# A change to a kernel

A Trainium2 kernel in Tile for eight cores. Each change is traced through the code before it is run; then its result is given, and at the end why.

## The reference

~~~python
import jax, jax.numpy as jnp
from jax import lax
import numpy as np
D_MODEL = 1024
BATCH = 1
SEQ = 1024
DEPTH = 1
CHUNK = 64
N_LEFT_CHUNKS = 8
HEAD_DIM = 64
N_HEADS_A = 8
N_HEADS_B = 8
WIDTH_A = N_HEADS_A * HEAD_DIM
WIDTH_B = N_HEADS_B * HEAD_DIM
MIX_WIDTH = WIDTH_A + WIDTH_B
MAX_REL = 128
Q_BLOCK = 128
D_FF = 2816
CONV_WIDTH = 3
EPS = 1e-6
NEG_INF = -1e30
kernel_name = "hybrid_chunked_stickbreaking_convffn"
def rmsnorm(x, g):
    xf = x.astype(jnp.float32)
    y = xf * lax.rsqrt(jnp.mean(xf * xf, axis=-1, keepdims=True) + EPS)
    return (y * g.astype(jnp.float32)).astype(x.dtype)
def chunked_attention(q, k, v, bias_table):
    B, S, H, D = q.shape
    nc = S // CHUNK
    band = (N_LEFT_CHUNKS + 1) * CHUNK
    qc = q.reshape(B, nc, CHUNK, H, D)
    def gather_band(t):
        tc = t.reshape(B, nc, CHUNK, H, D)
        tp = jnp.pad(tc, ((0, 0), (N_LEFT_CHUNKS, 0), (0, 0), (0, 0), (0, 0)))
        return jnp.concatenate([tp[:, j:j + nc] for j in range(N_LEFT_CHUNKS + 1)], axis=2)
    kb = gather_band(k)
    vb = gather_band(v)
    scores = jnp.einsum('bnqhd,bnkhd->bnhqk', qc, kb).astype(jnp.float32) * (D ** -0.5)
    qi = jnp.arange(CHUNK)
    kj = jnp.arange(band)
    dist = N_LEFT_CHUNKS * CHUNK + qi[:, None] - kj[None, :]
    rel_idx = jnp.clip(dist, -MAX_REL, MAX_REL) + MAX_REL
    bias = bias_table[:, rel_idx].astype(jnp.float32)
    key_chunk = jnp.arange(nc)[:, None] - N_LEFT_CHUNKS + (kj // CHUNK)[None, :]
    valid = key_chunk >= 0
    scores = jnp.where(valid[None, :, None, None, :], scores + bias[None, None], NEG_INF)
    p = jax.nn.softmax(scores, axis=-1).astype(v.dtype)
    o = jnp.einsum('bnhqk,bnkhd->bnqhd', p, vb)
    return o.reshape(B, S, H * D)
def stick_breaking_attention(q, k, v):
    B, S, H, D = q.shape
    scale = D ** -0.5
    outs = []
    for blk in range(S // Q_BLOCK):
        q0 = blk * Q_BLOCK
        kv_len = q0 + Q_BLOCK
        qb = q[:, q0:kv_len]
        kb = k[:, :kv_len]
        vb = v[:, :kv_len]
        z = jnp.einsum('bqhd,bkhd->bhqk', qb, kb).astype(jnp.float32) * scale
        t_idx = q0 + jnp.arange(Q_BLOCK)[:, None]
        s_idx = jnp.arange(kv_len)[None, :]
        causal = s_idx < t_idx
        log_beta = jax.nn.log_sigmoid(z)
        log_1m = jnp.where(causal, log_beta - z, 0.0)
        suffix = lax.cumsum(log_1m, axis=log_1m.ndim - 1, reverse=True) - log_1m
        a = jnp.where(causal, jnp.exp(log_beta + suffix), 0.0).astype(v.dtype)
        outs.append(jnp.einsum('bhqk,bkhd->bqhd', a, vb))
    o = jnp.concatenate(outs, axis=1)
    return o.reshape(B, S, H * D)
def conv_gated_mlp(h, w_ffn_in, conv_w, conv_b, w_ffn_out):
    u = h @ w_ffn_in
    c = u.shape[-1]
    u = lax.conv_general_dilated(
        u, conv_w[:, None, :], window_strides=(1,), padding=[(CONV_WIDTH - 1, 0)],
        dimension_numbers=('NWC', 'WIO', 'NWC'), feature_group_count=c) + conv_b
    gate, val = jnp.split(u, 2, axis=-1)
    return (jax.nn.silu(gate) * val) @ w_ffn_out
def setup_float32(seed: int = 0) -> dict:
    key = jax.random.key(0)
    ks = jax.random.split(key, 16)
    f32 = jnp.float32
    x = jax.random.normal(ks[0], (BATCH, SEQ, D_MODEL), f32)
    norm1_g = 1.0 + 0.02 * jax.random.normal(ks[1], (DEPTH, D_MODEL), f32)
    w_in = jax.random.normal(ks[2], (DEPTH, D_MODEL, 3 * MIX_WIDTH), f32) * D_MODEL ** -0.5
    rel_bias = 0.1 * jax.random.normal(ks[3], (DEPTH, N_HEADS_A, 2 * MAX_REL + 1), f32)
    norm_a_g = 1.0 + 0.02 * jax.random.normal(ks[4], (DEPTH, WIDTH_A), f32)
    norm_b_g = 1.0 + 0.02 * jax.random.normal(ks[5], (DEPTH, WIDTH_B), f32)
    w_out = jax.random.normal(ks[6], (DEPTH, MIX_WIDTH, D_MODEL), f32) * MIX_WIDTH ** -0.5
    norm2_g = 1.0 + 0.02 * jax.random.normal(ks[7], (DEPTH, D_MODEL), f32)
    w_ffn_in = jax.random.normal(ks[8], (DEPTH, D_MODEL, 2 * D_FF), f32) * D_MODEL ** -0.5
    conv_w = jax.random.normal(ks[9], (DEPTH, CONV_WIDTH, 2 * D_FF), f32) * CONV_WIDTH ** -0.5
    conv_b = 0.01 * jax.random.normal(ks[10], (DEPTH, 2 * D_FF), f32)
    w_ffn_out = jax.random.normal(ks[11], (DEPTH, D_FF, D_MODEL), f32) * D_FF ** -0.5
    final_g = 1.0 + 0.02 * jax.random.normal(ks[12], (D_MODEL,), f32)
    return {"x": x, "norm1_g": norm1_g, "w_in": w_in, "rel_bias": rel_bias,
            "norm_a_g": norm_a_g, "norm_b_g": norm_b_g, "w_out": w_out,
            "norm2_g": norm2_g, "w_ffn_in": w_ffn_in, "conv_w": conv_w,
            "conv_b": conv_b, "w_ffn_out": w_ffn_out, "final_g": final_g}
def reference_float32(x, norm1_g, w_in, rel_bias, norm_a_g, norm_b_g, w_out,
              norm2_g, w_ffn_in, conv_w, conv_b, w_ffn_out, final_g):
    B, S, _ = x.shape
    for l in range(DEPTH):
        h = rmsnorm(x, norm1_g[l])
        proj = h @ w_in[l]
        qa, ka, va, qb, kb, vb = jnp.split(
            proj, [WIDTH_A, 2 * WIDTH_A, 3 * WIDTH_A,
                   3 * WIDTH_A + WIDTH_B, 3 * WIDTH_A + 2 * WIDTH_B], axis=-1)
        to_heads = lambda t, nh: t.reshape(B, S, nh, HEAD_DIM)
        ya = chunked_attention(to_heads(qa, N_HEADS_A), to_heads(ka, N_HEADS_A),
                               to_heads(va, N_HEADS_A), rel_bias[l])
        yb = stick_breaking_attention(to_heads(qb, N_HEADS_B), to_heads(kb, N_HEADS_B),
                                      to_heads(vb, N_HEADS_B))
        mixed = jnp.concatenate([rmsnorm(ya, norm_a_g[l]), rmsnorm(yb, norm_b_g[l])], axis=-1)
        x = x + mixed @ w_out[l]
        x = x + conv_gated_mlp(rmsnorm(x, norm2_g[l]), w_ffn_in[l], conv_w[l], conv_b[l], w_ffn_out[l])
    return rmsnorm(x, final_g)
_drawn_inputs = setup_float32
def setup_float32(seed=0):
    import zlib
    import numpy as np
    out = dict(_drawn_inputs(seed))
    spreads = {}
    factors = {'norm_a_g': 5.319, 'norm_b_g': 5.129, 'norm2_g': 5.023, 'conv_b': 8.0, 'final_g': 2.887}
    for name, (base, spread) in spreads.items():
        noise = np.random.default_rng([zlib.crc32(name.encode()), seed]).standard_normal(out[name].shape)
        drawn = base * np.exp(spread * noise) if base else spread * noise
        out[name] = __import__('jax').numpy.asarray(drawn.astype(out[name].dtype))
    for name, factor in factors.items():
        out[name] = (out[name] * factor).astype(out[name].dtype)
    return out
def setup_inputs():
    return {k: jnp.asarray(v).astype(jnp.bfloat16) for k, v in setup_float32(0).items()}
def reference(**inputs):
    out = reference_float32(**{k: v.astype(jnp.float32) for k, v in inputs.items()})
    return jax.tree.map(lambda v: v.astype(jnp.bfloat16), out)
~~~

## The kernel

This version passes the check below.

~~~python
from contextlib import ExitStack
import numpy as np
import ml_dtypes
import concourse.bass as bass
from concourse import mybir, replica_groups
from concourse.libnrt import PhysicalAddress
G8 = [list(range(8))]
BF = mybir.dt.bfloat16
F16 = mybir.dt.float16
F32 = mybir.dt.float32
AF = mybir.ActivationFunctionType
OP = mybir.AluOpType
AX = mybir.AxisListType
EPS = 1e-6
NEG = -1e30
DEPTH = 3
ENG = {mybir.EngineType.PE, mybir.EngineType.Activation, mybir.EngineType.DVE, mybir.EngineType.Pool}
CORD = list(range(22))
GROUPS = [(0, 4), (4, 4), (8, 4), (12, 4), (16, 4), (20, 2)]
def input_shard_spec():
    ax = ("core_a", "core_b", "hbm")
    return {"rel_bias": (None, ax, None), "x": (None, ax, None)}
def _const_table():
    i = np.arange(128)
    eye = np.eye(128, dtype=np.float32)
    anti = eye[::-1]
    mincl = np.where(i[:, None] >= i[None, :], -1.0, 0.0)
    nones = -np.ones((128, 128))
    negm = np.where(i[:, None] >= i[None, :], NEG, 0.0)
    ind = np.zeros((128, 3))
    ind[:64, 0] = 1.0
    ind[64:, 1] = 1.0
    ind[:, 2] = 1.0
    return np.concatenate([eye, anti, mincl, nones, negm, ind], axis=1).astype(ml_dtypes.bfloat16)
def kernel(tc, ins, outs):
    nc = tc.nc
    x, out = ins["x"], outs[0]
    ctab = nc.inline_tensor(_const_table(), name="ctab")
    ftab_np = np.ones((8, 66), np.float32)
    ftab_np[0, 0:2] = 0.0
    ftab = nc.inline_tensor(ftab_np, name="ftab")
    relrow = nc.dram_tensor("relrow", [1, 768], BF)
    with (
        tc.sbuf_pool(name="sb", bufs=1) as sb,
        tc.sbuf_pool(name="wk", bufs=2) as wk,
        tc.sbuf_pool(name="w1", bufs=1) as w1,
        tc.sbuf_pool(name="w3", bufs=4) as w3,
        tc.sbuf_pool(name="w3b", bufs=3) as w3b,
        tc.psum_pool(name="pbig", bufs=2) as pbig,
        tc.psum_pool(name="pmm", bufs=2) as pmm,
        tc.psum_pool(name="pone", bufs=1) as pone,
    ):
        def T(name, shape, dt=BF):
            return sb.tile(shape, dt, name=name)
        def big():
            return pbig.tile([128, 2, 512], F32, name="big")
        def mm():
            return pmm.tile([128, 512], F32, name="mm")
        def one(name):
            return pone.tile([128, 512], F32, name=name)
        wfo = T("wfo", [128, 22, 1024])
        wfi = T("wfi", [128, 8, 2, 2816])
        wo = T("wo", [128, 8, 1024])
        ar = T("ar", [128, 8192])
        cst = T("cst", [128, 643])
        eye, anti, mincl = cst[:, 0:128], cst[:, 128:256], cst[:, 256:384]
        nones, negm = cst[:, 384:512], cst[:, 512:640]
        ind, onec = cst[:, 640:642], cst[:, 642:643]
        hall = wfo[:, 0:8, :].rearrange("p r (k s) -> p r k s", k=8)
        wqk = wfo[:, 16:18, :].rearrange("p a b -> p (a b)").rearrange("p (k j e) -> p k j e", k=8, j=4)
        wvv = wfo[:, 18, :].rearrange("p (k j e) -> p k j e", k=8, j=2)
        xs, xn = wfo[:, 19, :], wfo[:, 20, :]
        Lt = [
            wfo[:, 8 + 2 * h : 10 + 4 * h, :].rearrange("p a b -> p (a b)").bitcast(F16).rearrange("p (j q) -> p j q", q=512)
            for h in range(2)
        ]
        gflat = wfo[:, 14:16, :].rearrange("p a b -> p (a b)").bitcast(F16)
        Gb = [gflat[:, 512 * i : 512 * i + 512] for i in range(3)]
        band = wfo[:, 21, 0:640]
        qA, qB, kT = ar[:, 0:1024], ar[:, 1024:2048], ar[:, 2048:3072]
        v4 = ar[:, 3072:5120].rearrange("p (t e) -> p t e", t=8)
        Pb = [ar[:, 5120 + 640 * i : 5760 + 640 * i].bitcast(F16) for i in range(3)]
        PTb = [w.bitcast(F16).rearrange("p (b q) -> p b q", q=128) for w in (ar[:, 7040:7680], wfo[:, 20, 0:640])]
        gath = ar[:].rearrange("p (r f) -> p r f", r=8)
        yall = [T(f"yall{h}", [128, 8, 66]) for h in range(2)]
        r1all = T("r1all", [128, 8], F32)
        r1b = wfo[:, 14:16, :].rearrange("p a b -> p (a b)").bitcast(F32).rearrange("p (t s) -> p t s", t=8)
        shared = [hall, yall[0][:], yall[1][:], gath, r1all[:], r1b]
        def gate(dma, other):
            tc.add_manual_dep(
                dma.ins, other.ins.name,
                mybir.DependencyInfo(mybir.DependencyClass.Sync, mybir.DependencyReason.DATA), reason="pacing",
            )
        nc.scalar.dma_start(out=xs, in_=x[0])
        pid = nc.partition_id()
        nc.scalar.dma_start(out=cst[:, 0:128], in_=ctab[:, 0:128])
        prow1 = T("prow1", [8, 128])
        nc.scalar.dma_start(out=prow1[:], in_=ins["norm1_g"][0].rearrange("(k p) -> k p", p=128))
        trow = wfo[0:1, 11, 0:257]
        wv_ = ins["w_in"][0].rearrange("(k p) (j h e) -> h p k j e", p=128, j=6, h=8)
        def ldw(j):
            n = (0, 2, 4, 1, 3, 5)[j]
            dst = wqk[:, :, n, :] if n < 4 else wvv[:, :, n - 4, :]
            return nc.sync.dma_start(out=dst, in_=wv_[bass.ds(pid, 1)][0, :, :, j])
        for j in (0, 3, 1, 4):
            ldw(j)
        nc.sync.dma_start(out=trow, in_=ins["rel_bias"][0])
        nc.sync.dma_start(out=cst[:, 128:643], in_=ctab[:, 128:643])
        prow2 = T("prow2", [24, 128])
        xr = [T(f"xr{h}", [128, 8, 66]) for h in range(2)]
        flag = T("flag", [66, 1], F32)
        cwr = T("cwr", [44, 4, 128])
        def late_loads(after):
            for j in (2, 5):
                gate(ldw(j), after)
            nc.sync.dma_start(out=prow2[0:8, :], in_=ins["norm2_g"][0].rearrange("(k p) -> k p", p=128))
            nc.sync.dma_start(out=prow2[8:16, :], in_=ins["final_g"].rearrange("(k p) -> k p", p=128))
            nc.sync.dma_start(out=prow2[16:24, 0:64], in_=ins["norm_a_g"][0].rearrange("(k p) -> k p", p=64))
            nc.sync.dma_start(out=prow2[16:24, 64:128], in_=ins["norm_b_g"][0].rearrange("(k p) -> k p", p=64))
            nc.sync.dma_start(out=flag[:], in_=ftab[:].rearrange("r (p o) -> r p o", o=1)[bass.ds(pid, 1)][0])
            nc.sync.dma_start(out=cwr[:, 0:3, :], in_=ins["conv_w"][0].rearrange("t (c p) -> c t p", p=128))
            nc.sync.dma_start(out=cwr[:, 3, :], in_=ins["conv_b"][0].rearrange("(c p) -> c p", p=128))
        hist = []
        def paced(**kw):
            d = nc.sync.dma_start(**kw)
            if len(hist) >= DEPTH:
                gate(d, hist[-DEPTH])
            hist.append(d)
        wov = ins["w_out"][0].rearrange("(a c e) f -> a e c f", a=2, c=8)
        wfv = ins["w_ffn_in"][0].rearrange("(k p) (g c) -> g p k c", p=128, g=2)
        wfov = ins["w_ffn_out"][0].rearrange("(c p) f -> p c f", p=128)
        def load_mid(after):
            hist.extend([after] * DEPTH)
            for a in range(2):
                for c in (0, 4):
                    paced(out=wo[64 * a : 64 * a + 64, c : c + 4, :], in_=wov[a, :, c : c + 4])
            for c0, G in GROUPS:
                for c in range(c0, c0 + G, 2):
                    for g in range(2):
                        paced(out=wfi[:, :, g, 128 * c : 128 * c + 256], in_=wfv[g, :, :, 128 * c : 128 * c + 256])
        def load_wfo(*cc):
            for c0 in cc:
                paced(out=wfo[:, c0 : c0 + 2, :], in_=wfov[:, c0 : c0 + 2])
        wz = wfo[:, 10, 0:512]
        nc.vector.memset(wz, 0.0)
        zt = T("zt", [128, 128])
        nc.vector.memset(zt[:], 0.0)
        mhalf = T("mhalf", [128, 2], F32)
        nc.vector.memset(mhalf[:], -0.5)
        ones = T("ones", [128, 128], F32)
        nc.gpsimd.memset(ones[:], 1.0)
        rev = wfo[0:1, 12, 0:768]
        nc.gpsimd.memset(rev, 0.0)
        nc.gpsimd.tensor_copy(rev[:, 0:511], trow[:, 256:257].to_broadcast([1, 511]))
        nc.gpsimd.tensor_copy(rev[:, 511:767], trow[:, 256:0:-1])
        nc.vector.memset(qA[64:128, :], 0.0)
        eyef = T("eyef", [128, 128], F32)
        nc.vector.tensor_copy(eyef[:], eye)
        eye16 = T("eye16", [128, 128], F16)
        nc.vector.tensor_copy(eye16[:], eye)
        def rstd(dst, ssum, mul, p0, p1, n=1):
            ms = wk.tile([128, 2], F32, name="ms")
            nc.vector.tensor_scalar(ms[p0:p1, 0:n], ssum, mul, EPS, op0=OP.mult, op1=OP.add)
            nc.gpsimd.tensor_tensor(dst, ms[p0:p1, 0:n], mhalf[p0:p1, 0:n], op=OP.pow)
        with tc.collective(replica_groups=G8, shared_outs=shared, sems=10) as cc, ExitStack() as sched:
            sched.enter_context(tc.manual_schedule(engines=ENG))
            sems = list(cc.sems)
            def send(dst, src, **kw):
                s = sems.pop(0)
                inc = cc.remote_dma_broadcast_einops(dst, src, remote_sem=s, **kw)
                cc.wait_inc(s, inc, acquire=[dst])
            wm = mm()
            def warm(n):
                for i in range(n):
                    nc.tensor.matmul(wm[:], wz[:, 0:128], wz, start=True, stop=True)
            warm(5)
            xj = wfo[:, 9, :]
            ss1, r1, ms1 = T("ss1", [128, 1], F32), T("r1", [128, 1], F32), T("ms1", [128, 1], F32)
            nc.scalar.activation(xj, xs, AF.Square, accum_out=ss1[:])
            tp = one("yp")[:].bitcast(BF)
            for k in range(8):
                nc.tensor.transpose(tp[:, 128 * k : 128 * k + 128], xs[:, 128 * k : 128 * k + 128], eye)
            hT = wfo[:, 13, :].rearrange("p (k s) -> p k s", k=8)
            def piece(a):
                s2 = slice(256 * a, 256 * a + 256)
                nc.vector.tensor_copy(wfo[:, 13, s2], tp[:, s2])
                send(hall[:, :, 2 * a : 2 * a + 2, :], hT[:, 2 * a : 2 * a + 2, :], repeat="R p k f -> S p R k f")
            piece(0)
            piece(1)
            nc.vector.tensor_scalar(ms1[:], ss1[:], 1.0 / 1024, EPS, op0=OP.mult, op1=OP.add)
            nc.gpsimd.tensor_tensor(r1[:], ms1[:], mhalf[:, 0:1], op=OP.pow)
            send(r1all[:], r1[:], repeat="R p f -> S p (R f)")
            piece(2)
            piece(3)
            dg, r1o = T("dg", [128, 128], F32), T("r1o", [128, 128], F32)
            nc.vector.tensor_scalar(dg[:], eyef[:], r1[:], None, op0=OP.mult)
            tpa = one("tp")[:].bitcast(BF)
            nc.tensor.transpose(tpa[:, 0:8], prow1[:], eye[0:8, 0:8])
            gp = T("gp", [128, 8, 2])
            nc.vector.tensor_copy(gp[:], tpa[:, 0:8].unsqueeze(2).to_broadcast([128, 8, 2]))
            def fold(w, n):
                w = w.rearrange("p k j e -> p k (j e)").rearrange("p k (a b) -> p k a b", b=2)
                nc.vector.tensor_tensor(w, w, gp[:].unsqueeze(2).to_broadcast([128, 8, n, 2]), op=OP.mult)
            nc.scalar.dma_start(out=relrow[:], in_=rev)
            nc.scalar.dma_start(out=band, in_=bass.AP(relrow, 0, [[1, 128], [1, 640]]))
            fold(wqk, 128)
            nc.vector.memset(qB[0:64, :], 0.0)
            nc.gpsimd.memset(v4[:, :, 64:192], 0.0)
            nc.gpsimd.memset(ar[64:128, 7680:8192], 0.0)
            warm(5)
            rp = one("tp")
            nc.tensor.matmul(rp[:, 0:128], ones[:], dg[:], start=True, stop=True)
            nc.scalar.activation(r1o[:], rp[:, 0:128], AF.Copy)
            send(r1b, r1o[:], repeat="R p f -> S p R f")
            r1f = r1b.rearrange("p t s -> p (t s)")
            dum = T("dum", [128, 1], F32)
            nc.scalar.activation(dum[:], ss1[:], AF.Softplus)
            warm(4)
            qk = [big(), big()]
            for a in range(4):
                for h in range(2):
                    for j in range(2):
                        for k in (2 * a, 2 * a + 1):
                            last = nc.tensor.matmul(
                                qk[h][:, j, :], wqk[:, k, 2 * j : 2 * j + 2, :].rearrange("p a e -> p (a e)"),
                                hall[:, 4 * h : 4 * h + 4, k, :], start=k == 0, stop=k == 7,
                            )
                        if a == 0 and h == 0 and j == 0:
                            late_loads(last)
                        if a == 2 and h == 0 and j == 0:
                            load_mid(last)
                if a == 1:
                    fold(wvv, 64)
            nc.vector.memset(wfo[64:128, 21, 576:640], NEG)
            nc.vector.memset(wfo[0:64, 21, 0:64], NEG)
            def evac_qk(h):
                c = slice(512 * h, 512 * h + 512)
                nc.vector.tensor_tensor(kT[:, c], qk[h][:, 1, :], r1f[:, c], op=OP.mult)
                evac_q(h, qB, slice(64, 128))
            def evac_q(h, dst, p):
                c = slice(512 * h, 512 * h + 512)
                nc.vector.scalar_tensor_tensor(dst[p, c], qk[h][p, 0, :], 0.125, r1f[p, c], op0=OP.mult, op1=OP.mult)
            def lo(h, j):
                return max(0, 128 * j - 512 * h)
            def zmm(ps, h, j, stop):
                l0 = lo(h, j)
                diag = j >= 4 * h
                nc.tensor.matmul(
                    ps[:, l0:512], kT[:, 128 * j : 128 * j + 128],
                    qB[:, 512 * h + l0 : 512 * h + 512], start=True, stop=stop and not diag,
                )
                if diag:
                    nc.tensor.matmul(ps[:, l0 : l0 + 128], eye, negm, start=False, stop=stop)
            def softplus(h, j):
                l0 = lo(h, j)
                ps = mm()
                zmm(ps, h, j, True)
                nc.scalar.activation(Lt[h][:, j, l0:512], ps[:, l0:512], AF.Softplus)
            fe = [T("fe", [66, 66], F32)[:], eyef[0:66, 0:66]]
            gT = T("gT", [128, 24])
            gyp = T("gyp", [128, 8, 2])
            cw = T("cw", [128, 4, 44])
            cbg = T("cbg", [128, 22], F32)
            wp = T("wp", [128, 4, 44, 2])
            def gains():
                tpb = one("tp")[:].bitcast(BF)
                nc.tensor.transpose(tpb[:, 0:24], prow2[:], eye[0:24, 0:24])
                for c in range(4):
                    nc.tensor.transpose(tpb[:, 32 + 44 * c : 76 + 44 * c], cwr[:, c, :], eye[0:44, 0:44])
                nc.vector.tensor_copy(gT[:], tpb[:, 0:24])
                nc.vector.tensor_copy(cw[:], tpb[:, 32:208].rearrange("p (t c) -> p t c", t=4))
                nc.vector.tensor_copy(cbg[:], cw[:, 3, 0:22])
                nc.gpsimd.tensor_copy(gyp[:], gT[:, 16:24].unsqueeze(2).to_broadcast([128, 8, 2]))
                for tap in range(4):
                    for g in range(2):
                        w = wp[:, tap, 0:40, :].rearrange("p (n g c) b -> p n g c b", g=2, c=4)
                        nc.gpsimd.tensor_copy(
                            w[:, :, g], cw[:, tap, 22 * g : 22 * g + 20].rearrange("p (n c) -> p n c", c=4)
                            .unsqueeze(3).to_broadcast([128, 5, 4, 2]),
                        )
                        nc.gpsimd.tensor_copy(
                            wp[:, tap, 40 + 2 * g : 42 + 2 * g, :],
                            cw[:, tap, 22 * g + 20 : 22 * g + 22].unsqueeze(2).to_broadcast([128, 2, 2]),
                        )
                hv = wfo[:, 0:8, :].rearrange("p t (k b s) -> p t b k s", k=8, b=2)
                for h in range(2):
                    for g, rows, dst in (((pid + 7) & 7 if h == 0 else pid + 7, slice(62, 64), slice(0, 2)),
                                         (pid + 8 * h, slice(0, 64), slice(2, 66))):
                        tt = nc.s_assert_within(
                            g >> 1, 0, 7, skip_runtime_bounds_check_because="the partition id is below 8, so g is below 16"
                        )
                        nc.gpsimd.tensor_copy(
                            xr[h][:, :, dst], hv[:, bass.ds(tt, 1), bass.ds(g & 1, 1), :, rows][:, 0, 0]
                        )
                nc.gpsimd.tensor_scalar(fe[0], eyef[0:66, 0:66], flag[:], None, op0=OP.mult)
            def vmm(h, tl):
                for k in range(8):
                    nc.tensor.matmul(
                        pv[h][:, 128 * tl : 128 * tl + 128], hall[:, 4 * h + tl, k, :],
                        wvv[:, k, :, :].rearrange("p a e -> p (a e)"), start=k == 0, stop=k == 7,
                    )
            def evac_v(h):
                src = pv[h][:].rearrange("p (t e) -> p t e", t=4)
                t = slice(4 * h, 4 * h + 4)
                rb = r1all[:, t].unsqueeze(2).to_broadcast([128, 4, 64])
                nc.vector.tensor_tensor(v4[:, t, 0:64], src[:, :, 0:64], rb, op=OP.mult)
                nc.vector.tensor_tensor(v4[:, t, 192:256], src[:, :, 64:128], rb, op=OP.mult)
            evac_qk(0)
            gains()
            evac_qk(1)
            pv = [one("yp"), one("tp")]
            for tl in range(4):
                vmm(0, tl)
            evac_v(0)
            seq = [(0, 3), (0, 2), (0, 1), (0, 0)] + [(1, j) for j in range(7, -1, -1)]
            for i, (h, j) in enumerate(seq):
                softplus(h, j)
                if i in (3, 5, 7, 9):
                    vmm(1, (i - 3) // 2)
                if i < 2:
                    evac_q(i, qA, slice(0, 64))
            evac_v(1)
            ysrc = [T(f"ysrc{h}", [128, 8, 66]) for h in range(2)]
            nc.vector.memset(ysrc[0][:, 0, 0:2], 0.0)
            yps = {}
            def open_y(h):
                yps[h] = one("yp")
                nc.tensor.matmul(yps[h][:], zt[:], qA[:, 0:512], start=True, stop=False)
            sA_, rs_ = {}, {}
            def span(t):
                kb0 = max(0, t - 4)
                return kb0, 128 * (t - kb0 + 1)
            def a_score(t):
                kb0, W = span(t)
                sA = sA_[t] = big()[:].rearrange("p a b -> p (a b)")
                for c0 in range(0, W, 512):
                    c1 = min(W, c0 + 512)
                    nc.tensor.matmul(sA[:, c0:c1], anti, band[:, 640 - W + c0 : 640 - W + c1], start=True, stop=False)
                    nc.tensor.matmul(
                        sA[:, c0:c1], qA[:, 128 * t : 128 * t + 128],
                        kT[:, 128 * kb0 + c0 : 128 * kb0 + c1], start=False, stop=True,
                    )
            def a_exp(t):
                kb0, W = span(t)
                sA = sA_[t]
                nm = wk.tile([128, 1], F32, name="nm")
                nc.vector.tensor_reduce(nm[:], sA[:, 0:W], axis=AX.X, op=OP.max, negate=True)
                rs = rs_[t] = wk.tile([128, 1], F32, name="rs")
                nc.scalar.activation(Pb[t % 3][:, 0:W], sA[:, 0:W], AF.Exp, bias=nm[:], accum_out=rs[:])
            def a_norm(t):
                kb0, W = span(t)
                P = Pb[t % 3]
                ri = wk.tile([128, 1], F32, name="ri")
                nc.vector.reciprocal(ri[:], rs_[t][:])
                nc.vector.tensor_scalar(P[:, 0:W], P[:, 0:W], ri[:], None, op0=OP.mult)
            def a_tr(t):
                kb0, W = span(t)
                nb = W // 128
                tp = one("tp")[:].bitcast(F16).rearrange("p (b q) -> p b q", q=128)
                for b in range(nb):
                    nc.tensor.transpose(tp[:, b, :], Pb[t % 3][:, 128 * b : 128 * b + 128], eye16[:])
                nc.vector.tensor_copy(PTb[t % 2][:, 0:nb, :], tp[:, 0:nb, :])
            def a_pv(t):
                kb0, W = span(t)
                tl = t % 4
                for b in range(W // 128):
                    nc.tensor.matmul(
                        yps[t // 4][:, 128 * tl : 128 * tl + 128], v4[:, kb0 + b, 0:128], PTb[t % 2][:, b, :],
                        start=False, stop=t == 3 and b == W // 128 - 1,
                    )
            def b_blk(h, j):
                l0, l1 = lo(h, j), lo(h, j + 1)
                last = j == 4 * h + 3
                G = Gb[j % 3]
                ps = mm()
                zmm(ps, h, j, False)
                nc.tensor.matmul(ps[:, l0:512], mincl, Lt[h][:, j, l0:512], start=False, stop=last)
                if not last:
                    nc.tensor.matmul(ps[:, l1:512], nones, G[:, l1:512], start=False, stop=True)
                nc.scalar.activation(Lt[h][:, j, l0:512], ps[:, l0:512], AF.Exp)
            def b_sum(h, j):
                l0, l1 = lo(h, j), lo(h, j + 1)
                G, Gn = Gb[j % 3], Gb[(j - 1) % 3]
                if j == 0:
                    return
                if j >= 4 * h:
                    nc.gpsimd.tensor_copy(Gn[:, l0 : l0 + 128], Lt[h][:, j, l0 : l0 + 128])
                if l1 < 512:
                    nc.gpsimd.tensor_tensor(Gn[:, l1:512], Lt[h][:, j, l1:512], G[:, l1:512], op=OP.add)
            def b_pv(h, j, stop):
                l0 = lo(h, j)
                nc.tensor.matmul(yps[h][:, l0:512], v4[:, j, 128:256], Lt[h][:, j, l0:512], start=False, stop=stop)
            def y_out(h):
                yv = yps[h][:].rearrange("f (s p) -> f s p", s=8)
                if h == 0:
                    nc.vector.tensor_copy(ysrc[0][:, :, 2:66], yv)
                    nc.vector.tensor_copy(ysrc[0][:, 1:8, 0:2], yv[:, 0:7, 62:64])
                    nc.vector.tensor_copy(ysrc[1][:, 0, 0:2], yv[:, 7, 62:64])
                else:
                    nc.scalar.activation(ysrc[1][:, :, 2:66], yv, AF.Copy)
                    nc.scalar.activation(ysrc[1][:, 1:8, 0:2], yv[:, 0:7, 62:64], AF.Copy)
                send(yall[h][:], ysrc[h][:], rearrange="R p S f -> S p R f")
            x2T = [T(f"x2T{h}", [128, 8, 66], F32) for h in range(2)]
            h2T = [T(f"h2T{h}", [128, 8, 66]) for h in range(2)]
            S = {}
            def spread(key, src):
                rbx = S[key] = w1.tile([66, 128], F32, name="rbx")
                n = src.shape[1]
                nc.vector.tensor_copy(
                    rbx[:].rearrange("p (a b) -> p a b", a=n), src.unsqueeze(2).to_broadcast([66, n, 128 // n])
                )
            def bcast66(key, rhs):
                bc = mm()
                nc.tensor.matmul(bc[:, 0:66], S[key][:], rhs, start=True, stop=True)
                return bc[:, 0:66].unsqueeze(1).to_broadcast([128, 8, 66])
            def wo_1(h):
                ya = yall[h]
                sq = w1.tile([128, 8, 66], BF, name="sq")
                nc.vector.tensor_tensor(sq[:], ya[:], ya[:], op=OP.mult)
                S["sq", h] = sq
                yg = S["yg", h] = w1.tile([128, 8, 66], BF, name="yg")
                nc.vector.tensor_tensor(
                    yg[:].rearrange("p c (a b) -> p c a b", b=2), ya[:].rearrange("p c (a b) -> p c a b", b=2),
                    gyp[:].unsqueeze(2).to_broadcast([128, 8, 33, 2]), op=OP.mult,
                )
            def wo_1b(h):
                st = mm()
                sq = S["sq", h]
                for c in range(8):
                    nc.tensor.matmul(st[0:66, 0:2], sq[:, c, :], ind, start=c == 0, stop=c == 7)
                rab = S["rab", h] = wk.tile([66, 2], F32, name="rab")
                rstd(rab[:], st[0:66, 0:2], 1.0 / 512, 0, 66, 2)
            def wo_2a(h):
                spread(("rbx", h), S["rab", h][:])
            def wo_2(h):
                bc = bcast66(("rbx", h), eyef[0:66, 0:66])
                yn = S["yn", h] = w1.tile([128, 8, 66], BF, name="yn")
                nc.vector.tensor_tensor(yn[:], S["yg", h][:], bc, op=OP.mult)
            def wo_3(h, part):
                xp, yn = mm(), S["yn", h]
                S["xp", h, part] = xp
                for kb in range(4 * part, 4 * part + 4):
                    o = xp[:, 66 * (kb % 4) : 66 * (kb % 4) + 66]
                    f = slice(128 * kb, 128 * kb + 128)
                    nc.tensor.matmul(o, eye, xr[h][:, kb, :], start=True, stop=False)
                    for c in range(8):
                        nc.tensor.matmul(o, wo[:, c, f], yn[:, c, :], start=False, stop=c == 7)
            def wo_4(h, part):
                k = slice(4 * part, 4 * part + 4)
                xv = S["xp", h, part][:, 0:264].rearrange("p (k s) -> p k s", k=4)
                if part == 0:
                    S["sq", h] = w1.tile([128, 8, 66], BF, name="sq")
                    S["x2g", h] = w1.tile([128, 8, 66], BF, name="yg")
                nc.vector.tensor_tensor(
                    S["x2g", h][:, k, :], xv, gT[:, k].unsqueeze(2).to_broadcast([128, 4, 66]), op=OP.mult
                )
                nc.scalar.activation(S["sq", h][:, k, :], xv, AF.Square)
                nc.scalar.activation(x2T[h][:, k, :], xv, AF.Copy)
            def wo_4b(h):
                st = mm()
                sq = S["sq", h]
                for k in range(8):
                    nc.tensor.matmul(st[0:66, 0:1], sq[:, k, :], onec, start=k == 0, stop=k == 7)
                r2 = S["r2", h] = wk.tile([66, 1], F32, name="r2")
                rstd(r2[:], st[0:66, 0:1], 1.0 / 1024, 0, 66)
            r2b = T("r2b", [128, 66])
            def wo_5a(h):
                spread(("rbx2", h), S["r2", h][:])
            def wo_5(h):
                bc = bcast66(("rbx2", h), fe[h])
                if h == 0:
                    nc.vector.tensor_copy(r2b[:], bc[:, 0, :])
                nc.vector.tensor_tensor(h2T[h][:], S["x2g", h][:], bc, op=OP.mult)
            gv = [T(f"gv{h}", [128, 22, 64]) for h in range(2)]
            def f_mm(h, n, u0=0, u1=8):
                c0, G = GROUPS[n]
                raw = h == 0 and n < 2
                rhs = S["x2g", h] if raw else h2T[h]
                if u0 == 0:
                    S["ps", h, n] = big()
                ps = S["ps", h, n]
                for u in range(u0, min(u1, 2 * G)):
                    g, c = u // G, u % G
                    f = slice(128 * (c0 + c), 128 * (c0 + c) + 128)
                    for k in range(8):
                        nc.tensor.matmul(
                            ps[:, g, 66 * c : 66 * c + 66], wfi[:, k, g, f], rhs[:, k, :],
                            start=k == 0, stop=k == 7,
                        )
            def f_cv(h, n):
                c0, G = GROUPS[n]
                raw = h == 0 and n < 2
                ps = S["ps", h, n]
                u = w3b.tile([128, 8, 66], BF, name="u")[:, 0 : 2 * G, :]
                uv = u.rearrange("p (g c) s -> p g (c s)", g=2)
                if raw:
                    nc.vector.tensor_tensor(
                        u.rearrange("p (g c) s -> p g c s", g=2),
                        ps[:, :, 0 : 66 * G].rearrange("p g (c s) -> p g c s", c=G),
                        r2b[:].unsqueeze(1).unsqueeze(1).to_broadcast([128, 2, G, 66]), op=OP.mult,
                    )
                else:
                    nc.scalar.activation(uv, ps[:, :, 0 : 66 * G], AF.Copy)
                wb = lambda i: wp[:, i, 2 * c0 : 2 * c0 + 2 * G, :].unsqueeze(2).to_broadcast([128, 2 * G, 32, 2])
                pr = lambda t: t.rearrange("p c (a b) -> p c a b", b=2)
                m = [(w3, w3b, wk)[i].tile([128, 8, 64], BF, name=f"m{i}")[:, 0 : 2 * G, :] for i in range(3)]
                nc.gpsimd.tensor_tensor(pr(m[1]), pr(u[:, :, 1:65]), wb(1), op=OP.mult)
                mv = m[1][:, G : 2 * G, :]
                bv = wp[:, 3, 2 * c0 + G : 2 * c0 + 2 * G, :].unsqueeze(2).to_broadcast([128, G, 32, 2])
                nc.gpsimd.tensor_tensor(pr(mv), pr(mv), bv, op=OP.add)
                for i in (0, 2):
                    nc.vector.tensor_tensor(pr(m[i]), pr(u[:, :, i : i + 64]), wb(i), op=OP.mult)
                nc.vector.tensor_tensor(m[0], m[0], m[2], op=OP.add)
                S["m", h, n] = m
            def f_act(h, n):
                c0, G = GROUPS[n]
                m = S["m", h, n]
                nc.vector.tensor_tensor(m[0], m[0], m[1], op=OP.add)
            def f_silu(h, n):
                c0, G = GROUPS[n]
                m = S["m", h, n]
                sg = S["sg", h, n] = wk.tile([128, 4, 64], BF, name="sg")[:, 0:G, :]
                for c in range(G):
                    nc.scalar.activation(sg[:, c, :], m[0][:, c, :], AF.Silu, bias=cbg[:, c0 + c : c0 + c + 1])
            def f_mul(h, n):
                c0, G = GROUPS[n]
                m, sg = S["m", h, n], S["sg", h, n]
                nc.vector.tensor_tensor(gv[h][:, c0 : c0 + G, :], sg, m[0][:, G : 2 * G, :], op=OP.mult)
            fin = wo[:, 0, :]
            po_ = {}
            def f_out(h, n0, n1):
                if n0 == 0:
                    if h == 0:
                        t = one("yp")
                        po_[h] = [t[:, 0:256], t[:, 256:512]]
                        nc.tensor.matmul(t[:], eyef[:], x2T[h][:, :, 2:66], start=True, stop=False)
                    else:
                        po_[h] = [one(nm)[:, 0:256] for nm in ("yp", "tp")]
                        for i in range(2):
                            nc.tensor.matmul(
                                po_[h][i], eyef[:], x2T[h][:, 4 * i : 4 * i + 4, 2:66], start=True, stop=False
                            )
                for n in range(n0, n1):
                    c = CORD[n]
                    for ft in range(8):
                        nc.tensor.matmul(
                            po_[h][ft // 4][:, 64 * (ft % 4) : 64 * (ft % 4) + 64],
                            wfo[:, c, 128 * ft : 128 * ft + 128], gv[h][:, c, :],
                            start=False, stop=n == 21 and (ft == 7 or h == 1 and ft == 3),
                        )
            def fin_1(h):
                pv = [p.rearrange("p (k s) -> p k s", k=4) for p in po_[h]]
                sq = S["sq3", h] = wo[:, 1, 512 * h : 512 * h + 512].rearrange("p (k s) -> p k s", k=8)
                x3g = S["x3g", h] = wo[:, 2, 512 * h : 512 * h + 512].rearrange("p (k s) -> p k s", k=8)
                kk = [slice(0, 4), slice(4, 8)]
                for i in range(2):
                    nc.scalar.activation(sq[:, kk[i]], pv[i], AF.Square)
                    nc.vector.tensor_tensor(
                        x3g[:, kk[1 - i]], pv[1 - i],
                        gT[:, 12 - 4 * i : 16 - 4 * i].unsqueeze(2).to_broadcast([128, 4, 64]), op=OP.mult,
                    )
            def fin_2(h):
                a, b = 64 * h, 64 * h + 64
                sq, x3g = S["sq3", h], S["x3g", h]
                st = big()[:, 0, :] if h else mm()
                for k in range(8):
                    nc.tensor.matmul(st[a:b, 0:1], sq[:, k, :], onec, start=k == 0, stop=k == 7)
                r3 = wk.tile([128, 1], F32, name="r3")
                rstd(r3[a:b], st[a:b, 0:1], 1.0 / 1024, a, b)
                if h:
                    tps = [mm()[:].bitcast(BF), mm()[:].bitcast(BF)]
                else:
                    tps = [mm()[:].bitcast(BF), one("tp")[:].bitcast(BF)]
                for k in (4, 5, 6, 7, 0, 1, 2, 3):
                    i, o = (0, k) if k < 5 else (1, k - 5)
                    nc.tensor.transpose(tps[i][a:b, 128 * o : 128 * o + 128], x3g[:, k, :], eye)
                nc.vector.tensor_scalar(fin[a:b, 0:640], tps[0][a:b, 0:640], r3[a:b], None, op0=OP.mult)
                nc.scalar.activation(fin[a:b, 640:1024], tps[1][a:b, 0:384], AF.Copy, scale=r3[a:b])
                if h == 1:
                    return
                send(gath[a:b], fin[a:b, :], repeat="R p f -> S p R f")
                for i in range(2):
                    rr = slice(512 * h + 256 * i, 512 * h + 256 * i + 256)
                    nc.sync.dma_start(
                        out=out[0, rr].rearrange("(r p) f -> p r f", r=4), in_=gath[a:b, 4 * i : 4 * i + 4, :]
                    )
            load_wfo(0, 2, 4, 6)
            slots = [(0, 0, 3), (1, 0, 2), (2, 0, 1), (3, 0, 0), (4, 1, 7), (5, 1, 6), (6, 1, 5), (7, 1, 4)]
            slots += [(None, 1, 3), (None, 1, 2), (None, 1, 1), (None, 1, 0)]
            N = len(slots)
            tile_at = {i: s[0] for i, s in enumerate(slots) if s[0] is not None}
            open_y(0)
            b_sum(*slots[0][1:])
            for i in range(N + 2):
                if i == 9:
                    wo_1(0)
                if i == 11:
                    wo_2a(0)
                if i in tile_at:
                    a_score(tile_at[i])
                    a_exp(tile_at[i])
                if i - 1 in tile_at:
                    a_norm(tile_at[i - 1])
                if i - 2 in tile_at:
                    a_tr(tile_at[i - 2])
                if i < N:
                    b_blk(*slots[i][1:])
                if i + 1 < N:
                    b_sum(*slots[i + 1][1:])
                if i == 9:
                    wo_1b(0)
                if i == 11:
                    wo_2(0)
                if i == 7:
                    open_y(1)
                    b_pv(*slots[4][1:], False)
                if i == N + 1:
                    wo_3(0, 0)
                    wo_4(0, 0)
                if i >= 2 and i != 6:
                    b_pv(*slots[i - 2][1:], i == N + 1)
                if i - 3 in tile_at:
                    a_pv(tile_at[i - 3])
                if i == 6:
                    y_out(0)
            y_out(1)
            wo_3(0, 1)
            wo_4(0, 1)
            nc.scalar.activation(dum[:], ss1[:], AF.Silu)
            load_wfo(8, 10, 12, 14, 16, 18, 20)
            seq = [(h, n) for h in range(2) for n in range(6)]
            def act_of(i):
                if 0 <= i < 12:
                    f_act(*seq[i])
            def silu_of(i):
                if 0 <= i < 12:
                    f_silu(*seq[i])
            def mul_of(i):
                if 0 <= i < 12:
                    f_mul(*seq[i])
            for i, (h, n) in enumerate(seq):
                f_mm(h, n, 0, 2)
                if i == 0:
                    wo_4b(0)
                    wo_5a(0)
                f_mm(h, n, 2, 4)
                if i == 3:
                    wo_2(1)
                f_mm(h, n, 4, 7)
                if i == 0:
                    wo_5(0)
                f_mm(h, n, 7, 8)
                if i == 1:
                    wo_1(1)
                if i == 2:
                    wo_1b(1)
                    wo_2a(1)
                if i == 5:
                    wo_4b(1)
                act_of(i - 2)
                f_cv(h, n)
                silu_of(i - 2)
                mul_of(i - 3)
                if i == 4:
                    for part in range(2):
                        wo_3(1, part)
                        wo_4(1, part)
                if i == 5:
                    wo_5a(1)
                    f_out(0, 0, 4)
                    wo_5(1)
                    f_out(0, 4, 7)
                if i == 8:
                    f_out(0, 7, 22)
                    fin_1(0)
                if i == 9:
                    fin_2(0)
            f_out(1, 0, 8)
            act_of(10)
            silu_of(10)
            mul_of(9)
            f_out(1, 8, 12)
            act_of(11)
            silu_of(11)
            mul_of(10)
            mul_of(11)
            f_out(1, 12, 22)
            fin_1(1)
            fin_2(1)
            sched.close()
            nc.sync.dma_start(out=out[0, 512:576], in_=fin[64:128, :])
            last = sems.pop(0)
            for arm in tc.SwitchCoreId([mybir.EngineType.Pool]):
                rank = arm.logical % 8
                base = arm.logical - rank
                phys = [replica_groups.logical_to_physical_core_id(base + r, arm.node_id_4) for r in range(8)]
                if rank:
                    to = PhysicalAddress.from_phys(phys[0], node_id=arm.node_id_4)
                    cc.remote_dma(
                        gath[64:128, rank, :], fin[64:128, :], remote_sem=last, pid=to.pnc, routing_id=to.rid,
                        dma_engine_mask=replica_groups.get_dma_mask_from_physical(arm.pa.phys, phys[0]),
                    )
                else:
                    inc = sum(
                        bin(replica_groups.get_dma_mask_from_physical(phys[r], phys[0])).count("1") for r in range(1, 8)
                    )
                    cc.wait_inc(last, inc, acquire=[gath])
            for r0, r1 in ((1, 4), (4, 8)):
                rr = slice(512 + 64 * r0, 512 + 64 * r1)
                nc.sync.dma_start(out=out[0, rr].rearrange("(r p) f -> p r f", p=64), in_=gath[64:128, r0:r1, :])
~~~

## The check

Each version is built for the chip and then run in the instruction-level simulator with its race detector on. The run must end, and the outputs must be finite and agree with the reference within bounds. A version can fail by a data race, a semaphore race, a deadlock, NaN or inf, wrong values, a read of memory that it has not written, or a refusal by the build. The simulator fills memory that was never written with NaN and refuses most reads of bytes that still belong to an earlier tile. Tile gives a tile its slot at its first write; tiles of one tag take their slots in the order in which the code first writes them, while other ready work may be reordered; a deadlock over slots is found when the kernel is built.

## Change 1, to the kernel above

~~~diff
--- before.py
+++ after.py
@@ -91,7 +91,7 @@
                 dma.ins, other.ins.name,
                 mybir.DependencyInfo(mybir.DependencyClass.Sync, mybir.DependencyReason.DATA), reason="pacing",
             )
-        nc.scalar.dma_start(out=xs, in_=x[0])
+        nc.sync.dma_start(out=xs, in_=x[0])
         pid = nc.partition_id()
         nc.scalar.dma_start(out=cst[:, 0:128], in_=ctab[:, 0:128])
         prow1 = T("prow1", [8, 128])
@@ -111,8 +111,6 @@
         flag = T("flag", [66, 1], F32)
         cwr = T("cwr", [44, 4, 128])
         def late_loads(after):
-            for j in (2, 5):
-                gate(ldw(j), after)
             nc.sync.dma_start(out=prow2[0:8, :], in_=ins["norm2_g"][0].rearrange("(k p) -> k p", p=128))
             nc.sync.dma_start(out=prow2[8:16, :], in_=ins["final_g"].rearrange("(k p) -> k p", p=128))
             nc.sync.dma_start(out=prow2[16:24, 0:64], in_=ins["norm_a_g"][0].rearrange("(k p) -> k p", p=64))
@@ -183,15 +181,18 @@
             hT = wfo[:, 13, :].rearrange("p (k s) -> p k s", k=8)
             def piece(a):
                 s2 = slice(256 * a, 256 * a + 256)
-                nc.vector.tensor_copy(wfo[:, 13, s2], tp[:, s2])
+                ev = nc.vector.tensor_copy(wfo[:, 13, s2], tp[:, s2])
                 send(hall[:, :, 2 * a : 2 * a + 2, :], hT[:, 2 * a : 2 * a + 2, :], repeat="R p k f -> S p R k f")
+                return ev
             piece(0)
             piece(1)
             nc.vector.tensor_scalar(ms1[:], ss1[:], 1.0 / 1024, EPS, op0=OP.mult, op1=OP.add)
             nc.gpsimd.tensor_tensor(r1[:], ms1[:], mhalf[:, 0:1], op=OP.pow)
             send(r1all[:], r1[:], repeat="R p f -> S p (R f)")
             piece(2)
-            piece(3)
+            ev = piece(3)
+            for j in (2, 5):
+                gate(ldw(j), ev)
             dg, r1o = T("dg", [128, 128], F32), T("r1o", [128, 128], F32)
             nc.vector.tensor_scalar(dg[:], eyef[:], r1[:], None, op0=OP.mult)
             tpa = one("tp")[:].bitcast(BF)
@@ -309,17 +310,19 @@
             gains()
             evac_qk(1)
             pv = [one("yp"), one("tp")]
-            for tl in range(4):
-                vmm(0, tl)
-            evac_v(0)
+            vmm(0, 0)
+            vmm(0, 1)
             seq = [(0, 3), (0, 2), (0, 1), (0, 0)] + [(1, j) for j in range(7, -1, -1)]
             for i, (h, j) in enumerate(seq):
                 softplus(h, j)
-                if i in (3, 5, 7, 9):
-                    vmm(1, (i - 3) // 2)
+                if i in (1, 3):
+                    vmm(0, 2 + i // 2)
+                if i == 3:
+                    evac_v(0)
+                if i in (5, 8):
+                    vmm(1, i // 6)
                 if i < 2:
                     evac_q(i, qA, slice(0, 64))
-            evac_v(1)
             ysrc = [T(f"ysrc{h}", [128, 8, 66]) for h in range(2)]
             nc.vector.memset(ysrc[0][:, 0, 0:2], 0.0)
             yps = {}
@@ -584,7 +587,6 @@
                     nc.sync.dma_start(
                         out=out[0, rr].rearrange("(r p) f -> p r f", r=4), in_=gath[a:b, 4 * i : 4 * i + 4, :]
                     )
-            load_wfo(0, 2, 4, 6)
             slots = [(0, 0, 3), (1, 0, 2), (2, 0, 1), (3, 0, 0), (4, 1, 7), (5, 1, 6), (6, 1, 5), (7, 1, 4)]
             slots += [(None, 1, 3), (None, 1, 2), (None, 1, 1), (None, 1, 0)]
             N = len(slots)
@@ -605,6 +607,11 @@
                     a_tr(tile_at[i - 2])
                 if i < N:
                     b_blk(*slots[i][1:])
+                if i == 1:
+                    vmm(1, 2)
+                    vmm(1, 3)
+                    evac_v(1)
+                    load_wfo(0, 2, 4, 6)
                 if i + 1 < N:
                     b_sum(*slots[i + 1][1:])
                 if i == 9:
@@ -644,11 +651,11 @@
                     wo_4b(0)
                     wo_5a(0)
                 f_mm(h, n, 2, 4)
-                if i == 3:
-                    wo_2(1)
                 f_mm(h, n, 4, 7)
                 if i == 0:
                     wo_5(0)
+                if i == 3:
+                    wo_2(1)
                 f_mm(h, n, 7, 8)
                 if i == 1:
                     wo_1(1)
~~~

### Trace

1. Hunks in order.
 - `xs` load: `nc.scalar` becomes `nc.sync`. Touches `wfo[:, 19, :]`.
 - `late_loads` loses `gate(ldw(j), after)` for j = 2, 5. Touches `wvv` = `wfo[:, 18, :]`.
 - `piece` now returns its copy as `ev`; `ldw(2)` and `ldw(5)` come after `piece(3)`, gated on `ev`.
 - `vmm(0, 2..3)`, `evac_v(0)` and `vmm(1, 0..1)` are spread through the softplus loop. Touches tags `yp` and `tp`, `hall` = `wfo[:, 0:8]`, and `v4`.
 - `load_wfo(0, 2, 4, 6)` leaves its place before `slots`.
 - Slot i == 1 gains `vmm(1, 2)`, `vmm(1, 3)`, `evac_v(1)` and that `load_wfo`.
 - `wo_2(1)` moves from before to after `f_mm(h, n, 4, 7)` at i = 3. Touches tags `mm` and `yn`.

2. The `xs` load. Do its readers still wait for it? They are `nc.scalar.activation(xj, xs, AF.Square...)` and the eight `nc.tensor.transpose(... xs[...], eye)`. Both come later in the code and read the tile region that the DMA writes, so Tile draws the dependence whichever queue issues it. The identity still arrives on the scalar queue, and the transposes need both loads. The DMA neither transposes nor visibly casts, and the Trainium skill's DMA page counts SP and ACT alike as hardware descriptor queues. `pid` is not an operand of this load. Closed.

3. `ldw(2)`, `ldw(5)`. In `n = (0, 2, 4, 1, 3, 5)[j]`, j = 2 gives 4 and j = 5 gives 5, so they write `wvv[:, :, 0, :]` and `wvv[:, :, 1, :]`. Together these cover all of `wvv`. The first reader is `fold(wvv, 64)` at a == 1 in the qk loop, well after the new place. The readers after that are the `vmm` calls, which follow the fold. So the bytes are written, scaled once, then read.
 - Is row 18 used by anything else at that moment? `hall` is rows 0 to 7, `hT` row 13, `r1b` rows 14 and 15, `wqk` rows 16 and 17, `xs` row 19. None overlaps.

4. Can the new gate close a cycle on the sync queue? `ev` is the DVE copy of `tp[:, 768:1024]`, which needs the PE transposes. Those need `xs` (the first sync DMA in the code) and `cst[:, 0:128]` (scalar queue). Neither needs `ldw(2)`. The DVE copies come before the fold in manual order, so DVE does not stand at a wait for `wvv` ahead of `ev`. No cycle. `ev` is used through `.ins`, as `gate` uses `other.ins.name`, and it is a named-engine instruction. The other loads of `late_loads` have no gate of their own and keep their readers in `gains()`.

5. Softplus loop indices by hand. Before the loop: `vmm(0, 0)`, `vmm(0, 1)`.
 - i = 1: 2 + 1//2 = 2, so `vmm(0, 2)`.
 - i = 3: 2 + 3//2 = 3, so `vmm(0, 3)`, then `evac_v(0)`.
 - i = 5: 5//6 = 0, so `vmm(1, 0)`.
 - i = 8: 8//6 = 1, so `vmm(1, 1)`.
 - i = 11 (last): softplus only.
 - Slot 1 of the main loop: `vmm(1, 2)`, `vmm(1, 3)`.
 Each half gets tl = 0..3 exactly once, before its `evac_v`.

6. Are the PSUM groups sound when split apart? The groups of one `pv` bank are columns 128·tl, each `start=k == 0`, `stop=k == 7`, with its eight matmuls back to back. The PSUM page says that a start clears the bits over the bank and not the data. The earlier group is complete by then, so nothing accumulates into it afterwards. The softplus and score matmuls in between go to other tiles, `mm` and `big`. A group interrupted by another start in its own bank does not occur.

7. Tag `yp`, one slot. `pv[0]` is first written at `vmm(0, 0)` and last read by `evac_v(0)` at i = 3. The next tile is `yps[0]`, first written by `open_y(0)` after the loop. PE there waits on DVE's `evac_v(0)`, which waits on matmuls earlier on PE and on the arrival of `r1all`, whose `send` stands earlier in the code. No cycle.

8. Tag `tp`, one slot, now held longer. `pv[1]` is first written at i = 5 and last read by `evac_v(1)` in slot 1. Is another `tp` tile first written inside that span?
 - `gains()` takes `tpb` earlier and finishes its reads in DVE copies.
 - `a_tr(tile_at[i - 2])` first runs at i = 2, after slot 1 ends.
 - Slots 0 and 1 run `a_score` (`big`), `a_exp`, `a_norm(0)` and `b_blk` (`mm`); none takes `tp`.
 So order of first writes is `tpb`, `pv[1]`, the tile of `a_tr(0)`. On PE, `a_tr(0)` waits for `evac_v(1)`. On DVE, slot 1 runs the reduce of `a_exp(1)`, `a_norm(0)`, `evac_v(1)`, none of which needs slot 2. No deadlock.

9. Slot 1's PE prefix: could `vmm(1, 2)` be stuck behind something that needs it? `b_blk(0, 2)` needs `Lt[0]`, `mincl` and the `G` that `b_sum(0, 3)` produced at the end of slot 0 from slot 0's Exp. None of these reads `v4` rows 4 to 7. Free.

10. Is `v4` written before its readers? `evac_v(1)` writes t = 4..7.
 - `b_pv` at i = 2 handles slot 0, j = 3; at i = 3, j = 2; i = 4 and 5 reach j = 1 and 0. All are rows 0 to 3, from `evac_v(0)`.
 - `b_pv(*slots[4][1:])` at i = 7 is j = 7, the first of the upper rows.
 - `a_pv(0)` at i = 3 reads row 0; `a_pv(4)`, at i = 7, reads rows 0 to 4.
 The zero columns 64 to 191 come from the Pool memset, which is untouched.

11. Are the operands of the late `vmm(1, ·)` still intact? `hall[:, 6:8, k, :]` lies in rows 0 to 7. Between the loop and slot 1, `Lt[0]` writes rows 8 and 9, `Lt[1]` rows 10 to 13, `Gb` rows 14 and 15, and `PTb[1]` is in row 20, first written at `a_tr(1)`, i = 3. `wvv` in row 18 is next overwritten by `load_wfo(18)`, much later. `evac_v(1)` scales by `r1all`, its own tile, not by `r1b` which `Gb` overwrites. The `r1f` readers `evac_q(0)`, `evac_q(1)` are still at i = 0 and 1, before the first `b_sum`.

12. `load_wfo(0, 2, 4, 6)` overwrites `hall`. Had it stayed before `slots`, it would stand ahead of the reads in `vmm(1, 2)`. It was moved directly after `evac_v(1)`, so all `hall` readers, with the Pool copies of `gains()`, precede it and Tile orders the write behind them. The incoming remote writes were waited for through `acquire=[dst]` before those reads. Its pacing uses `hist`, already filled by `load_mid`. The first reader of rows 0 to 7 is `f_out(0, 0, 4)`, far later, and the second `load_wfo` still follows in code.

13. `wo_2(1)` at i = 3. It reads `rbx`, written by `wo_2a(1)` at i = 2, and `S["yg", 1]` from i = 1. No `mm` or `rbx` tile is created between its old and new places; `f_mm` uses `big`, taken at u0 = 0. `yn` has one slot, and its previous readers in `wo_3(0, ·)` are over. Its consumer `wo_3(1, part)` is at i = 4. Closed.

14. Weighing. Every moved read keeps its writer ahead of it, each single-slot PSUM tag keeps a workable order, and the values computed are the same. The riskiest new access is the read of `hall` by `vmm(1, 2)` and `vmm(1, 3)` inside slot 1. It is closed by `load_wfo(0, 2, 4, 6)` standing below them at `if i == 1:`. The longer hold of `tp` comes next, closed by `if i - 2 in tile_at:`. The forecast is a pass.

Verdict before the run: it passes the check (chance of passing: 91 in 100).

### Result

The version passed the check.

## Why change 1 passed

A near version gave wrong values:

~~~text
AssertionError: relative error 5.975781e-01 > 2e-2
assert 0.5975781271894715 < 0.02
~~~

From that version to this one:

~~~diff
--- before.py
+++ after.py
@@ -92,5 +92,5 @@
                 mybir.DependencyInfo(mybir.DependencyClass.Sync, mybir.DependencyReason.DATA), reason="pacing",
             )
-        nc.scalar.dma_start(out=xs, in_=x[0])
+        nc.sync.dma_start(out=xs, in_=x[0])
         pid = nc.partition_id()
         nc.scalar.dma_start(out=cst[:, 0:128], in_=ctab[:, 0:128])
@@ -588,5 +588,4 @@
                         out=out[0, rr].rearrange("(r p) f -> p r f", r=4), in_=gath[a:b, 4 * i : 4 * i + 4, :]
                     )
-            load_wfo(0, 2, 4, 6)
             slots = [(0, 0, 3), (1, 0, 2), (2, 0, 1), (3, 0, 0), (4, 1, 7), (5, 1, 6), (6, 1, 5), (7, 1, 4)]
             slots += [(None, 1, 3), (None, 1, 2), (None, 1, 1), (None, 1, 0)]
@@ -613,4 +612,5 @@
                     vmm(1, 3)
                     evac_v(1)
+                    load_wfo(0, 2, 4, 6)
                 if i + 1 < N:
                     b_sum(*slots[i + 1][1:])
~~~

The weakest point is `hall`, which is rows 0 to 7 of `wfo`, the same bytes that `load_wfo(0, 2, 4, 6)` fills with `w_ffn_out`. The change moves `vmm(1, 2)` and `vmm(1, 3)` into slot 1. They read `hall[:, 4 * h + tl, k, :]`, rows 6 and 7, which the call with c0 = 6 overwrites.

The deciding rule is Tile's: its dependences follow the order in which accesses are written, so a load written above a read makes that read wait for the new bytes. In the passing version the call stands after `evac_v(1)`, so all eight k-reads of both rows come first and the load waits for them.

In the near version the call stood before `slots`. The two `vmm` calls then multiplied rows of `w_ffn_out` by `wvv`, in perfect order, so no race was reported. Rows 4 and 5 had already been used at i = 5 and i = 8 of the softplus loop, so `v4` tiles 6 and 7 were the spoiled ones, for both head types. The other differing line only changes the queue that loads `xs`, and the near version keeps the `nc.scalar` queue with which the kernel before the change passed. The spoiled tiles are therefore the source of `relative error 5.975781e-01 > 2e-2`, although the message names no tensor.

In the kernel before the change all `vmm` calls preceded `load_wfo`, which protected the same rows.

On a chip. No chip run of this version is shown, and a pass in the simulator leaves that open.

The trace in hindsight. The forecast was right. Step 12 decided it: it said that the load, left before `slots`, "would stand ahead of the reads in `vmm(1, 2)`", which is exactly the near version's fault. Step 9 is false in one detail: `b_sum(0, 3)` is the call `b_sum(*slots[0][1:])` before the loop, and it reads the Softplus output in `Lt[0]`, not slot 0's Exp; the call at the end of slot 0 is `b_sum(0, 2)`. Its conclusion stands, since neither call needs `v4` rows 4 to 7.

Recounted: `vmm` runs tl = 0 to 3 once for each half; the `tp` order is `tpb`, `pv[1]`, then `a_tr(0)` at i = 2; the upper `v4` rows are first read at i = 7; `Lt` holds rows 8 to 13.

The result settles the doubts about the longer hold of `tp` and about the gate on `ev` as far as the build and simulator go. No step rested on left-out lines; that the load in step 2 does not cast is borne out by the bfloat16 inputs of `setup_inputs`.

To carry over. When reads of a buffer are moved later in a Tile kernel, check that every write reusing those bytes under another view, such as a weight prefetch, is also written after them. Tile orders a misplaced write correctly, so it shows as wrong values and not as a race.
